# A change to a kernel

A Trainium2 kernel in Tile for eight cores. Each change is traced through the code before it is run; then its result is given, and at the end why.

## The inputs

From the reference program:

~~~python
D_MODEL = 1024
BATCH = 1
SEQ = 512
DEPTH = 1
GRID_W = 64
HEAD_DIM = 64
N_Q_HEADS = 8
N_KV_HEADS = 2
Q_PER_KV = N_Q_HEADS // N_KV_HEADS
ATTN_WIDTH = N_Q_HEADS * HEAD_DIM
KV_WIDTH = N_KV_HEADS * HEAD_DIM
Q_BLOCK = 128
ROPE_THETA = 10000.0
AXIAL_DIM = HEAD_DIM // 2
SSD_D_INNER = D_MODEL
SSD_HEADDIM = 64
SSD_HEADS = SSD_D_INNER // SSD_HEADDIM
SSD_GROUPS = 2
SSD_HEADS_PER_GROUP = SSD_HEADS // SSD_GROUPS
SSD_STATE = 128
CONV_K = 5
CHUNK = 128
CONV_CH = SSD_D_INNER + 2 * SSD_GROUPS * SSD_STATE
N_BRANCH = 2
D_FF = ((8 * D_MODEL // 3 + 255) // 256) * 256
EPS = 1e-6
IN_SPLITS = (ATTN_WIDTH, KV_WIDTH, KV_WIDTH, SSD_D_INNER, CONV_CH, 2 * SSD_HEADS, N_BRANCH * D_MODEL)
D_IN_PROJ = sum(IN_SPLITS)
kernel_name = "hybrid_gqa_ssd_gated_sandwich_block"
_drawn_inputs = setup_float32
def setup_float32(seed: int = 0) -> dict:
    key = jax.random.key(0)
    ks = jax.random.split(key, 24)
    L = DEPTH
    nrm = lambda k, shape, fan_in: jax.random.normal(k, shape, jnp.float32) * fan_in ** -0.5
    gain = lambda k, shape: 1.0 + 0.05 * jax.random.normal(k, shape, jnp.float32)
    dt0 = jnp.exp(jax.random.uniform(ks[6], (2, L, SSD_HEADS), jnp.float32, math.log(1e-3), math.log(1e-1)))
    dt_bias = dt0 + jnp.log(-jnp.expm1(-dt0))
    a_log = jnp.log(jax.random.uniform(ks[7], (2, L, SSD_HEADS), jnp.float32, 1.0, 16.0))
    return {
        "x": jax.random.normal(ks[0], (BATCH, SEQ, D_MODEL), jnp.float32),
        "w_in": nrm(ks[1], (L, D_MODEL, D_IN_PROJ), D_MODEL),
        "q_norm": gain(ks[2], (L, HEAD_DIM)),
        "k_norm": gain(ks[3], (L, HEAD_DIM)),
        "conv_w": nrm(ks[4], (L, CONV_K, CONV_CH), CONV_K),
        "conv_b": 0.02 * jax.random.normal(ks[5], (L, CONV_CH), jnp.float32),
        "dt_bias_f": dt_bias[0],
        "dt_bias_b": dt_bias[1],
        "a_log_f": a_log[0],
        "a_log_b": a_log[1],
        "d_skip": 1.0 + 0.1 * jax.random.normal(ks[8], (L, SSD_HEADS), jnp.float32),
        "ssd_norm": gain(ks[9], (L, SSD_D_INNER)),
        "w_attn_proj": nrm(ks[10], (L, ATTN_WIDTH, D_MODEL), ATTN_WIDTH),
        "w_ssd_proj": nrm(ks[11], (L, SSD_D_INNER, D_MODEL), SSD_D_INNER),
        "w_out": nrm(ks[12], (L, D_MODEL, D_MODEL), D_MODEL),
        "norm1_pre": gain(ks[13], (L, D_MODEL)),
        "norm1_post": gain(ks[14], (L, D_MODEL)),
        "norm2_pre": gain(ks[15], (L, D_MODEL)),
        "norm2_post": gain(ks[16], (L, D_MODEL)),
        "w_gate_up": nrm(ks[17], (L, D_MODEL, 2 * D_FF), D_MODEL),
        "w_down": nrm(ks[18], (L, D_FF, D_MODEL), D_FF),
    }
def setup_float32(seed=0):
    import zlib
    import numpy as np
    out = dict(_drawn_inputs(seed))
    spreads = {}
    factors = {'q_norm': 8.0, 'k_norm': 8.0, 'conv_b': 2.845}
    for name, (base, spread) in spreads.items():
        noise = np.random.default_rng([zlib.crc32(name.encode()), seed]).standard_normal(out[name].shape)
        drawn = base * np.exp(spread * noise) if base else spread * noise
        out[name] = __import__('jax').numpy.asarray(drawn.astype(out[name].dtype))
    for name, factor in factors.items():
        out[name] = (out[name] * factor).astype(out[name].dtype)
    return out
def setup_inputs():
    return {k: jnp.asarray(v).astype(jnp.bfloat16) for k, v in setup_float32(0).items()}
~~~

## The kernel

This version passes the check below.

~~~python
from contextlib import ExitStack
import numpy as np
import ml_dtypes
import concourse.bass as bass
from concourse import mybir
F32 = mybir.dt.float32
BF = mybir.dt.bfloat16
ALU = mybir.AluOpType
ACT = mybir.ActivationFunctionType
AX = mybir.AxisListType
GROUPS = [list(range(8))]
EPS = 1e-6
def input_shard_spec():
    return {}
def _consts():
    p = np.arange(128)
    mf = (p[:, None] <= p[None, :]).astype(float)
    mb = (p[:, None] >= p[None, :]).astype(float)
    sel = np.zeros((128, 4, 128))
    for h in range(4):
        sel[h * 3:h * 3 + 3, h, :] = 1.0
    inv = 10000.0 ** (-np.arange(0, 32, 2, dtype=np.float32) / 32)
    ang = np.zeros((128, 4, 2, 16), np.float32)
    for b in range(4):
        t = b * 128 + p
        ang[:, b, 0] = (t // 64).astype(np.float32)[:, None] * inv
        ang[:, b, 1] = (t % 64).astype(np.float32)[:, None] * inv
    cb = np.concatenate([np.eye(128), np.ones((128, 128)), mf, mb, 1e30 * (1 - mf), 1e30 * (1 - mb),
                         sel.reshape(128, 512)], axis=1)
    cf = np.concatenate([np.cos(ang).reshape(128, 128), np.sin(ang).reshape(128, 128)], axis=1).astype(np.float32)
    return cb.astype(ml_dtypes.bfloat16), cf
def kernel(tc, ins, outs):
    nc = tc.nc
    pe, dve, act, pool, sp = nc.tensor, nc.vector, nc.scalar, nc.gpsimd, nc.sync
    cb_np, cf_np = _consts()
    cb_d = nc.inline_tensor(cb_np, name="const_bf")
    cf_d = nc.inline_tensor(cf_np, name="const_f32")
    pid = nc.partition_id()
    grp = pid // 4
    x = ins["x"][0]
    w_in = ins["w_in"][0]
    out = outs[0][0]
    with (ExitStack() as stack, tc.sbuf_pool(name="sb", bufs=1) as sb, tc.psum_pool(name="ps", bufs=8) as ps,
          tc.manual_schedule(engines={mybir.EngineType.Activation, mybir.EngineType.PE,
                                      mybir.EngineType.DVE, mybir.EngineType.Pool,
                                      mybir.EngineType.SP})):
        def T(shape, dt, name, tag=None):
            return sb.tile(shape, dt, name=name, tag=tag or name)
        def P(shape=(128, 512), dt=F32, tag="bank"):
            return ps.tile(list(shape), dt, name=tag, tag=tag, bufs=6 if tag == "bank" else 2)
        def A():
            return P(tag="acc")
        rga = T([128, 8, 64], BF, "rga")
        rgs = T([128, 8, 64], BF, "rgs")
        ry = T([128, 8, 64], BF, "ry")
        ra = T([128, 8, 64], BF, "ra")
        hall = [T([128, 8, 2, 64], BF, f"hall{j}") for j in range(4)]
        rpart = [T([128, 8, 2 if j < 3 else 1, 64], BF, f"rpart{j}") for j in range(5)]
        rbc = [T([128, 8, 64], BF, f"rbc{j}") for j in range(2)]
        rout = [T([128, 8, 256], BF, f"rout{j}") for j in range(2)]
        shared = [rga, rgs, ry, ra] + hall + rpart + rout + rbc
        def tmp(name):
            return sb.tile([128, 512], F32, name=name, tag="tmp", bufs=4)
        zero = T([128, 512], BF, "zero")
        dve.memset(zero[:], 0.0)
        def warm(n):
            b = P()
            for _ in range(n):
                pe.matmul(b[:], lhsT=zero[:, 0:128], rhs=zero[:], start=True, stop=True)
        pr = T([64, 128], BF, "pr")
        prn = T([32, 128], BF, "prn")
        dve.memset(pr[32:64, :], 0.0)
        xs = [T([128, 1024], BF, f"x{t}", f"big{t}") for t in range(4)]
        for t in range(4):
            sp.dma_start(out=xs[t][:], in_=x[t * 128:(t + 1) * 128, :])
            if t == 0:
                sp.dma_start(out=pr[0:8, :], in_=ins["norm1_pre"][0].rearrange("(a b) -> a b", b=128))
        cb = T([128, 1280], BF, "cb")
        cf = T([128, 256], F32, "cf")
        pool.dma_start(out=cb[:, 0:256], in_=cb_d[:, 0:256])
        gqk = T([128, 2, 64], BF, "gqk")
        pool.dma_start(out=gqk[:, 0, :], in_=ins["q_norm"][0].partition_broadcast(128))
        pool.dma_start(out=gqk[:, 1, :], in_=ins["k_norm"][0].partition_broadcast(128))
        pool.dma_start(out=cf[:], in_=cf_d[:, :])
        p4 = T([128, 2, 4], BF, "p4")
        for j, nm in ((1, "a_log"), (0, "dt_bias")):
            for k, d in enumerate(["f", "b"]):
                pool.dma_start(out=p4[:, j, 2 * k:2 * k + 2],
                               in_=ins[f"{nm}_{d}"][0, bass.ds(pid * 2, 2)].partition_broadcast(128))
        cw, cbias = ins["conv_w"][0], ins["conv_b"]
        act.preload_act_table_set("natural_log_exp_and_others")
        act.dma_start(out=pr[38:58, :], in_=cw[:, 1024:1536].rearrange("t (c p) -> t c p", p=128))
        act.dma_start(out=pr[58:62, :], in_=cbias[0, 1024:1536].rearrange("(c p) -> c p", p=128))
        dsk = T([128, 1], BF, "dsk")
        for h in range(2):
            pool.dma_start(out=dsk[h * 64:(h + 1) * 64, :],
                           in_=ins["d_skip"][0, bass.ds(pid * 2 + h, 1)].partition_broadcast(64))
        def wcols(tile, dst, off, n, eng=sp):
            eng.dma_start(out=tile[:, :, dst:dst + n],
                          in_=w_in[:, bass.ds(off, n)].rearrange("(k p) c -> p k c", p=128))
        wt = T([128, 8, 196], BF, "wt")
        wx = T([128, 8, 128], BF, "wx")
        wBC = T([128, 8, 512], BF, "wBC")
        wz = T([128, 8, 128], BF, "wz")
        wga = T([128, 8, 128], BF, "wga")
        wgs = T([128, 8, 128], BF, "wgs")
        sp.dma_start(out=pr[32:37, :], in_=cw[:, bass.ds(pid * 128, 128)])
        sp.dma_start(out=pr[37:38, :], in_=cbias[:, bass.ds(pid * 128, 128)])
        wcols(wt, 0, pid * 64, 64)
        wcols(wt, 64, 512 + grp * 64, 64)
        wcols(wt, 128, 640 + grp * 64, 64)
        wcols(wt, 192, 3328 + pid * 2, 2)
        wcols(wt, 194, 3344 + pid * 2, 2)
        wcols(wBC, 0, 2816, 512)
        wcols(wx, 0, 1792 + pid * 128, 128)
        sp.dma_start(out=cb[:, 256:1280], in_=cb_d[:, 256:1280])
        for j, nm in enumerate(["norm1_post", "norm2_pre", "norm2_post", "ssd_norm"]):
            sp.dma_start(out=prn[8 * j:8 * j + 8, :], in_=ins[nm][0].rearrange("(a b) -> a b", b=128))
        wcols(wz, 0, 768 + pid * 128, 128)
        wcols(wga, 0, 3360 + pid * 128, 128)
        wcols(wgs, 0, 4384 + pid * 128, 128)
        wap = T([128, 8, 512], BF, "wap")
        wsp = T([128, 8, 1024], BF, "wsp")
        wo = T([128, 8, 1024], BF, "wo")
        wg = T([128, 8, 352], BF, "wg")
        wu = T([128, 8, 352], BF, "wu")
        wd = T([128, 3, 1024], BF, "wd")
        xo = T([64, 1024], BF, "xo")
        hold = T([1, 4], BF, "hold")
        def load_proj(after):
            sp.dma_start(out=hold[:, 0:2], in_=after)
            for j in range(2):
                sp.dma_start(out=wap[64 * j:64 * j + 64], in_=ins["w_attn_proj"][0][:, 512 * j:512 * j + 512]
                              .rearrange("(k p) c -> p k c", p=64))
            sp.dma_start(out=xo[:], in_=x[bass.ds(pid * 64, 64), :])
            sp.dma_start(out=wsp[:], in_=ins["w_ssd_proj"][0].rearrange("(k p) c -> p k c", p=128))
            sp.dma_start(out=wo[:], in_=ins["w_out"][0].rearrange("(k p) c -> p k c", p=128))
        def load_ffn(after):
            sp.dma_start(out=hold[:, 2:4], in_=after)
            wgu = ins["w_gate_up"][0]
            sp.dma_start(out=wg[:], in_=wgu[:, bass.ds(pid * 352, 352)].rearrange("(k p) c -> p k c", p=128))
            sp.dma_start(out=wu[:], in_=wgu[:, bass.ds(2816 + pid * 352, 352)].rearrange("(k p) c -> p k c", p=128))
            wdn = ins["w_down"][0]
            sp.dma_start(out=wd[:, 0:2, :],
                          in_=wdn[bass.ds(pid * 352, 256), :].rearrange("(k p) c -> p k c", p=128))
            sp.dma_start(out=wd[0:96, 2, :], in_=wdn[bass.ds(pid * 352 + 256, 96), :])
            for h in range(2):
                sp.dma_start(out=gpost[64 * h:64 * h + 64, :],
                              in_=ins["norm2_post"][0][512 * h:512 * h + 512].partition_broadcast(64))
        gpost = T([128, 512], BF, "gpost")
        ident, ones, triF, triB, bigF, bigB = (cb[:, i * 128:(i + 1) * 128] for i in range(6))
        sel = cb[0:12, 768:1280].rearrange("p (h m) -> p h m", h=4)
        cosv, sinv = (cf[:, 128 * i:128 + 128 * i].rearrange("p (b a i) -> p b a i", b=4, a=2)
                      for i in range(2))
        mhalf = T([128, 4], F32, "mhalf")
        dve.memset(mhalf[:], -0.5)
        epst = T([128, 1], F32, "epst")
        dve.memset(epst[:], EPS)
        LNEXP, SILU, EXP = "natural_log_exp_and_others", "silu_and_others", "exp_and_others"
        def rsqrt(dst, src, scale, n):
            v = sb.tile([128, 64], F32, name="rsq", tag="rsq", bufs=4)
            act.activation(v[:, 0:n], src, ACT.Ln, scale=scale, bias=epst[:])
            act.activation(dst, v[:, 0:n], ACT.Exp, scale=-0.5)
        gq = T([128, 2, 64], F32, "gq")
        pool.tensor_copy(gq[:, 0, :], gqk[:, 0, :])
        pool.tensor_scalar(gq[:, 1, :], gqk[:, 1, :], 8.0, None, ALU.mult)
        cosg = T([128, 4, 2, 64], F32, "cosg")
        sing = T([128, 4, 2, 64], F32, "sing")
        for j in range(2):
            cv, sv = (t[:, :, j, :].rearrange("p b (a h i) -> p b a h i", a=2, h=2) for t in (cosg, sing))
            gv = gq[:, j, :].rearrange("p (a h i) -> p a h i", a=2, h=2)
            for h in range(2):
                gb = [gv[:, :, q, :].unsqueeze(1).broadcast_to([128, 4, 2, 16]) for q in range(2)]
                pool.tensor_tensor(cv[:, :, :, h, :], cosv, gb[h], ALU.mult)
                pool.tensor_tensor(sv[:, :, :, h, :], sinv, gb[1 - h], ALU.mult)
        ea = T([128, 4], F32, "ea")
        ssq = T([128, 4, 2], F32, "ssq")
        sst = T([128, 4], F32, "sst")
        rst = T([128, 4], F32, "rst")
        drs = T([128, 4, 128], BF, "drs")
        warm(10)
        def squares(t):
            scr = tmp("scr")[:].bitcast(BF)
            act.activation(scr[:, 0:512], xs[t][:, 0:512], ACT.Square, accum_out=ssq[:, t, 0:1])
            dve.scalar_tensor_tensor(scr[:, 512:1024], xs[t][:, 512:1024], 1.0, xs[t][:, 512:1024],
                                     ALU.mult, ALU.mult, accum_out=ssq[:, t, 1:2])
        def scales(p):
            q = slice(2 * p, 2 * p + 2)
            dve.tensor_tensor(sst[:, q], ssq[:, q, 0], ssq[:, q, 1], ALU.add)
            rsqrt(rst[:, q], sst[:, q], 1.0 / 1024, 2)
        def diags(p):
            for t in (2 * p, 2 * p + 1):
                dve.tensor_scalar(drs[:, t, :], ident, rst[:, t:t + 1], None, ALU.mult)
        squares(0)
        squares(1)
        scales(0)
        squares(2)
        diags(0)
        g1 = T([128, 8], F32, "g1")
        tp2 = P((128, 40), BF)
        pe.transpose(tp2[:, 0:8], pr[0:8, :], ident[0:8, 0:8])
        dve.tensor_copy(g1[:], tp2[:, 0:8])
        xT = T([128, 8, 516], BF, "xT")
        dve.memset(xT[:, :, 0:2], 0.0)
        dve.memset(xT[:, :, 514:516], 0.0)
        xb = [P() for _ in range(4)] + [P(), P(), A(), A()]
        def xbank(p, k):
            return xb[4 * p + k // 2][:, (k % 2) * 256:(k % 2) * 256 + 256]
        def flip_x(p):
            for k in range(8):
                for t in range(2):
                    pe.matmul(xbank(p, k)[:, t * 128:(t + 1) * 128], lhsT=xs[2 * p + t][:, k * 128:(k + 1) * 128],
                              rhs=drs[:, 2 * p + t, :], start=True, stop=True)
        def evac_x(p, ks):
            n = slice(256 * p + 2, 256 * p + 258)
            for k in ks:
                if k % 4 < 2:
                    dve.tensor_scalar(xT[:, k, n], xbank(p, k), g1[:, k:k + 1], None, ALU.mult)
                else:
                    act.activation(xT[:, k, n], xbank(p, k), ACT.Copy, scale=g1[:, k:k + 1])
        flip_x(0)
        for _ in range(4):
            pe.matmul(xb[4][:], lhsT=zero[:, 0:128], rhs=zero[:], start=True, stop=True)
        squares(3)
        scales(1)
        evac_x(0, range(4))
        diags(1)
        evac_x(0, range(4, 8))
        flip_x(1)
        prT = T([128, 32], F32, "prT")
        tpp = tp2[:, 8:40]
        pe.transpose(tpp, pr[32:64, :], ident[32:64, 32:64])
        dve.tensor_scalar(prT[:], tpp, 0.5, None, ALU.mult)
        diagbc = T([128, 20, 128], BF, "diagbc")
        for t in range(3):
            pool.tensor_tensor(diagbc[:, 4 * t:4 * t + 4, :], ident.unsqueeze(1).broadcast_to([128, 4, 128]),
                               prT[:, 6 + 4 * t:10 + 4 * t].unsqueeze(2).broadcast_to([128, 4, 128]), ALU.mult)
        def act_diags(a, b):
            for i in range(a, b):
                act.activation(diagbc[:, i, :], ident, ACT.Copy, scale=prT[:, 6 + i:7 + i])
        evac_x(1, range(8))
        xh = T([128, 8, 68], BF, "xh")
        dve.tensor_copy(xh[:], xT[:, :, bass.ds(pid * 64, 68)])
        act.activation(ea[:], p4[:, 1, :], ACT.Exp)
        act_diags(12, 15)
        dskf = T([128, 1], F32, "dskf")
        v1 = T([128, 4, 64], BF, "v1")
        dtr = T([128, 4, 4], F32, "dtr")
        stk = T([128, 4, 384], BF, "stk")
        qb = []
        for hb in range(2):
            bk = P()
            v = bk[:, 0:392].rearrange("p (b c) -> p b c", b=2)
            for b in range(2):
                n = (2 * hb + b) * 128 + 2
                for k in range(8):
                    pe.matmul(v[:, b, :], lhsT=xT[:, k, n:n + 128], rhs=wt[:, k, :], start=(k == 0), stop=(k == 7))
            qb.append(v)
        cc = stack.enter_context(tc.collective(replica_groups=GROUPS, shared_outs=[t[:] for t in shared], sems=16))
        A2A = "R P S F -> S P R F"
        H, R_ = [], []
        def rstd(hb):
            rs = T([128, 2, 2], F32, f"rs{hb}")
            v = T([128, 2, 2], F32, f"rv{hb}")
            pool.tensor_scalar(v[:], H[hb][1][:], 64 * EPS, None, ALU.add)
            pool.tensor_tensor(rs[:], v[:], mhalf[:].rearrange("p (b j) -> p b j", b=2), ALU.pow)
            return rs
        def sumsq(hb):
            dve.tensor_reduce(H[hb][1][:], H[hb][5][:], AX.X, ALU.add)
        for hb in range(2):
            v = qb[hb]
            bs = slice(2 * hb, 2 * hb + 2)
            sq = T([128, 2, 2, 64], F32, f"sq{hb}")
            qkv = v[:, :, 0:128].rearrange("p b (j d) -> p b j d", j=2)
            act.activation(sq[:], qkv, ACT.Square)
            if hb == 0:
                act_diags(15, 20)
            t1 = T([128, 2, 2, 64], F32, f"qc{hb}")
            t2 = T([128, 2, 128], F32, f"qs{hb}")
            dve.tensor_tensor(dtr[:, bs, :], v[:, :, 192:196], p4[:, 0:1, :].broadcast_to([128, 2, 4]), ALU.add)
            dve.tensor_tensor(t1[:], qkv, cosg[:, bs], ALU.mult)
            rv, ov, gv = (t.rearrange("p b (a h i) -> p b a h i", a=4, h=2)
                          for t in (v[:, :, 0:128], t2[:], sing[:, bs].rearrange("p b j d -> p b (j d)")))
            H.append((bs, T([128, 2, 2], F32, f"ss{hb}"), t1, t2, ov, sq))
            if hb == 1:
                sumsq(1)
                R_.append(rstd(1))
            for h in range(2):
                dve.tensor_tensor(ov[:, :, :, h, :], rv[:, :, :, 1 - h, :], gv[:, :, :, h, :], ALU.mult)
            if hb == 0:
                sumsq(0)
                R_.append(rstd(0))
                diag = T([128, 5, 128], BF, "diag")
                for j in range(5):
                    dve.tensor_scalar(diag[:, j, :], ident, prT[:, j:j + 1], None, ALU.mult)
        def proj(w, b=None):
            b = b or P()
            for k in range(8):
                pe.matmul(b[:], lhsT=w[:, k, :], rhs=xT[:, k, 2:514], start=(k == 0), stop=(k == 7))
            return b
        bcp = P((128, 272))
        bcv = bcp[:].rearrange("p (c f) -> p c f", c=4)
        for c in range(4):
            for k in range(8):
                pe.matmul(bcv[:, 2 * (c % 2) + c // 2, :], lhsT=wBC[:, k, c * 128:(c + 1) * 128], rhs=xh[:, k, :],
                          start=(k == 0), stop=(k == 7))
        dt = T([128, 4, 4], F32, "dt")
        dta = T([128, 4, 4], F32, "dta")
        lndt = T([128, 4, 4], F32, "lndt")
        adt = T([128, 4, 4], F32, "adt")
        def combine(hb):
            bs, ss, t1, t2, ov, sq = H[hb]
            for h in range(2):
                dve.tensor_tensor(ov[:, :, :, h, :], t1[:].rearrange("p b j (a h i) -> p b (j a) h i", a=2, h=2)[:, :, :, h, :],
                                  ov[:, :, :, h, :], ALU.subtract if h == 0 else ALU.add)
        ubc = T([128, 4, 68], BF, "ubc")
        act.activation(dta[:], dtr[:], ACT.Abs)
        act.activation(ubc[:], bcv, ACT.Copy)
        act.activation(dta[:], dta[:], ACT.Exp, scale=-1.0)
        act.activation(dta[:], dta[:], ACT.Ln, bias=1.0)
        dve.scalar_tensor_tensor(dt[:], dtr[:], 0.0, dta[:], ALU.max, ALU.add)
        dve.tensor_scalar(lndt[:], dt[:], 1e-37, None, ALU.max)
        act.activation(lndt[:], lndt[:], ACT.Ln)
        act.preload_act_table_set(EXP)
        for hb in range(2):
            act.activation(v1[:, 2 * hb:2 * hb + 2, :], qb[hb][:, :, 128:192], ACT.Copy)
        combine(0)
        cbc = P((128, 256))
        ccv = cbc[:].rearrange("p (c f) -> p c f", c=4)
        for c in range(4):
            for t in range(5):
                d = 2 * (c % 2) + c // 2
                pe.matmul(ccv[:, d, :], lhsT=diagbc[:, 4 * t + c, :], rhs=ubc[:, d, t:t + 64],
                          start=(t == 0), stop=(t == 4))
        def split3(eng, src, nm):
            a3 = T([128, 4, 4, 3], BF, nm)
            r = [src] + [T([128, 4, 4], F32, f"{nm}r{i}") for i in range(2)]
            for i in range(3):
                eng.tensor_copy(a3[:, :, :, i], r[i][:])
                if i < 2:
                    eng.tensor_tensor(r[i + 1][:], r[i][:], a3[:, :, :, i], ALU.subtract)
            return a3
        pool.tensor_tensor(adt[:], dt[:], ea[:].unsqueeze(1).broadcast_to([128, 4, 4]), ALU.mult)
        d3 = split3(pool, adt, "d3")
        def qk_hi(hb):
            bs, ss, t1, t2, ov, sq = H[hb]
            qf = T([128, 2, 2, 64], F32, f"qf{hb}")
            dve.tensor_tensor(qf[:], t2[:].rearrange("p b (j d) -> p b j d", j=2),
                              R_[hb][:].unsqueeze(3).broadcast_to([128, 2, 2, 64]), ALU.mult)
            sv = stk[:, bs, :].rearrange("p b (j c d) -> p b j c d", j=3, c=2)
            return sv, qf
        def hi_copies(sv, qf):
            act.activation(sv[:, :, 0:3:2, 0, :], qf[:], ACT.Copy)
            act.activation(sv[:, :, 0, 1, :], qf[:, :, 0, :], ACT.Copy)
        def qk_lo(sv, qf):
            dve.tensor_tensor(sv[:, :, 1, :, :], qf[:, :, 0:1, :].broadcast_to([128, 2, 2, 64]), sv[:, :, 0, :, :],
                              ALU.subtract)
            dve.tensor_tensor(sv[:, :, 2, 1, :], qf[:, :, 1, :], sv[:, :, 2, 0, :], ALU.subtract)
        Q = [qk_hi(0)]
        pool.tensor_copy(dskf[:], dsk[:])
        ddsk = T([128, 128], BF, "ddsk")
        pool.tensor_scalar(ddsk[:], ident, dskf[:], None, ALU.mult)
        tbc = T([128, 4, 64], F32, "tbc")
        thbc = T([128, 4, 64], F32, "thbc")
        dve.tensor_tensor(tbc[:].rearrange("p (g j) f -> p g j f", g=2), ccv.rearrange("p (g j) f -> p g j f", g=2),
                          prT[:, 26:30].rearrange("p (j g) -> p g j", g=2).unsqueeze(3).broadcast_to([128, 2, 2, 64]),
                          ALU.add)
        act.activation(thbc[:], tbc[:], ACT.Tanh)
        combine(1)
        Q.append(qk_hi(1))
        sbc = T([128, 8, 2, 64], BF, "sbc")
        sb4 = sbc[:].rearrange("p (g q) j f -> p g q (j f)", g=2)
        th_, t_ = (t[:].rearrange("p (g j) f -> p g (j f)", g=2) for t in (thbc, tbc))
        dve.scalar_tensor_tensor(sb4[:, :, 0, :], th_, 1.0, t_, ALU.add, ALU.mult)
        dve.tensor_copy(sb4[:, :, 1:4, :], sb4[:, :, 0:1, :].broadcast_to([128, 2, 3, 128]))
        inc = sum(cc.remote_dma_broadcast_einops(rbc[j][:], sbc[:, :, j, :], remote_sem=cc.sems[15], rearrange=A2A)
                  for j in range(2))
        cc.wait_inc(cc.sems[15], inc, acquire=[t[:] for t in rbc])
        load_proj(sbc[0:1, 7, 0, 0:2])
        hi_copies(*Q[0])
        apos = T([128, 4, 4], F32, "apos")
        adts = T([128, 4, 4], F32, "adts")
        R = T([12, 512], BF, "R")
        abig = [T([128, 4, 128], F32, f"abig{c}", ["wx", "cosg", "sing", None][c]) for c in range(4)]
        def cumsums():
            cs = P()
            csv = cs[:, 0:48].rearrange("p (b h c) -> p b h c", b=4, h=4)
            for d, tri in ((0, triF), (1, triB)):
                h = slice(2 * d, 2 * d + 2)
                pe.matmul(csv[:, :, h, :], lhsT=tri, rhs=d3[:, :, h, :], start=True, stop=False)
                for j in range(1, 4) if d else range(3):
                    o_, n = (slice(0, j), j) if d else (slice(j + 1, 4), 3 - j)
                    pe.matmul(csv[:, o_, h, :], lhsT=ones, rhs=d3[:, j:j + 1, h, :].broadcast_to([128, n, 2, 3]),
                              start=False, stop=(j == 2 + d))
            dve.tensor_reduce(apos[:], csv, AX.X, ALU.add)
            pool.tensor_tensor(adts[:], apos[:], lndt[:], ALU.add)
            a3 = split3(pool, apos, "a3")
            return a3
        ux = T([128, 516], BF, "ux")
        pool.memset(ux[:, 0:2], 0.0)
        pool.memset(ux[:, 514:516], 0.0)
        bx = proj(wx)
        a3 = cumsums()
        hi_copies(*Q[1])
        act.activation(ux[:, 2:514], bx[:], ACT.Copy)
        for q in Q:
            qk_lo(*q)
        xc = A()
        zb = A()
        def z_proj(ks):
            for k in ks:
                pe.matmul(zb[:], lhsT=wz[:, k, :], rhs=xT[:, k, 2:514], start=(k == 0), stop=(k == 7))
        z_proj(range(4))
        for tap in range(5):
            pe.matmul(xc[:], lhsT=diag[:, tap, :], rhs=ux[:, tap:tap + 512], start=(tap == 0), stop=(tap == 4))
        tx, thx = tmp("tx"), tmp("thx")
        act.activation(tx[:], xc[:], ACT.Identity, bias=prT[:, 5:6])
        for c in (0, 2):
            pool.tensor_tensor(abig[c][:], (bigB if c >= 2 else bigF).unsqueeze(1).broadcast_to([128, 4, 128]),
                               adts[:, :, c].unsqueeze(2).broadcast_to([128, 4, 128]), ALU.subtract)
        qs = [P((128, 512), BF) for _ in range(3)]
        for b in range(4):
            n = slice(b * 128, b * 128 + 128)
            pe.transpose(qs[0][:, n], stk[:, b, 0:128], ident)
            pe.transpose(qs[1][:, n], stk[:, b, 256:384], ident)
            pe.transpose(qs[2][:, n], stk[:, b, 128:256], ident)
        QQ = T([128, 512], BF, "QQ")
        KK = T([128, 512], BF, "KK")
        QL = T([128, 512], BF, "QL")
        act.activation(KK[:], qs[1][:], ACT.Copy)
        dve.tensor_copy(QQ[:], qs[0][:])
        dve.tensor_copy(QL[:], qs[2][:])
        act.activation(thx[:], tx[:], ACT.Tanh)
        xcT = T([128, 512], BF, "xcT")
        pool.tensor_scalar(thx[:], thx[:], 1.0, None, ALU.add)
        pool.tensor_tensor(xcT[:], thx[:], tx[:], ALU.mult)
        for c in (1, 3):
            pool.tensor_tensor(abig[c][:], (bigB if c >= 2 else bigF).unsqueeze(1).broadcast_to([128, 4, 128]),
                               adts[:, :, c].unsqueeze(2).broadcast_to([128, 4, 128]), ALU.subtract)
        def rows(a3):
            rT = P((12, 512), BF)
            for b in range(4):
                pe.transpose(rT[:, b * 128:(b + 1) * 128], a3[:, b, :, :].rearrange("p h s -> p (h s)"), ident)
            dve.tensor_copy(R[:], rT[:])
        pbs = [None] * 4
        ptT = [None] * 4
        def score(b):
            n = slice(b * 128, b * 128 + 128)
            s = P()
            pe.matmul(s[:], lhsT=QQ[:, n], rhs=KK[:], start=True, stop=False)
            pe.matmul(s[:], lhsT=QL[:, n], rhs=KK[:], start=False, stop=True)
            negm = T([128, 1], F32, f"negm{b}")
            dve.tensor_reduce(negm[:], s[:], AX.X, ALU.max, negate=True)
            pb = T([128, 512], BF, f"pb{b}")
            psum = T([128, 1], F32, f"psum{b}")
            pbs[b] = pb, psum, s, negm
        def score_exp(b):
            pb, psum, s, negm = pbs[b]
            act.activation(pb[:], s[:], ACT.Exp, bias=negm[:], accum_out=psum[:])
        def soft(b):
            pb, psum = pbs[b][0:2]
            dve.reciprocal(psum[:], psum[:])
            pool.tensor_tensor(pb[:], pb[:], psum[:].broadcast_to([128, 512]), ALU.mult)
        def flip(b):
            pt_ = P((128, 1024), BF)
            for i in range(2):
                for c in range(4):
                    n = 512 * i + 128 * c
                    pe.transpose(pt_[:, n:n + 128], pbs[b + i][0][:, c * 128:(c + 1) * 128], ident)
                pT = ptT[b + i] = T([128, 512], BF, f"pT{b + i}")
                dve.tensor_copy(pT[:], pt_[:, 512 * i:512 * i + 512])
        def pv(b):
            for c in range(4):
                pe.matmul(o[0:64, b * 128:b * 128 + 128], lhsT=v1[:, c, :], rhs=ptT[b][:, c * 128:(c + 1) * 128],
                          start=(c == 0), stop=(c == 3))
        if True:
            rows(a3)
            CBs = []
            for b in range(4):
                s = P()
                pe.matmul(s[:], lhsT=rbc[0][:, 2 * b:2 * b + 2, :].rearrange("p r f -> p (r f)"),
                          rhs=rbc[1][:].rearrange("p r f -> p (r f)"), start=True, stop=True)
                t = T([128, 512], BF, f"CB{b}")
                if b % 2 == 1:
                    act.activation(t[:], s[:], ACT.Copy)
                else:
                    dve.tensor_copy(t[:], s[:])
                CBs.append(t)
            def decay(h):
                banks = []
                for d in (0, 1):
                    c = 2 * d + h
                    al = P()
                    pe.matmul(al[:], lhsT=sel[:, c, :], rhs=R[:], start=True, stop=True)
                    df = tmp("df")
                    dve.tensor_tensor(df[:], al[:], abig[c][:].rearrange("p b l -> p (b l)"), ALU.add)
                    banks.append((al, df))
                return banks
            banks0 = decay(0)
            score(0)
            score(1)
            score(2)
            score(3)
            def decays(h, banks, E):
                (bf, df), (bb, db) = banks
                ef = T([128, 512], BF, f"ef{h}", ("tbc", "thbc")[h])
                dg = E[:].rearrange("p (b f) -> p b f", b=4)[:, :, 0:128]
                def diagonal():
                    act.activation(dg, db[:].rearrange("p (b l) -> p b l", b=4), ACT.Exp, scale=-1.0)
                    act.activation(ef[:], df[:], ACT.Exp, scale=-1.0)
                    if not h:
                        add()
                def add():
                    dve.tensor_tensor(dg, dg, ef[:].rearrange("p (b l) -> p b l", b=4), ALU.add)
                if h:
                    diagonal()
                for b in range(4):
                    n = 128 * b
                    e = E[:, 512 * b:512 * b + 512]
                    if b > 0:
                        act.activation(e[:, 0:n], bb[:, 0:n], ACT.Exp, scale=-1.0, bias=adts[:, b, 2 + h:3 + h])
                    if b < 3:
                        act.activation(e[:, n + 128:512], bf[:, n + 128:512], ACT.Exp, scale=-1.0,
                                       bias=adts[:, b, h:h + 1])
                    if b == 1 and not h:
                        diagonal()
                return add
            def products(h, E):
                ms = []
                for b in range(4):
                    m = sb.tile([128, 512], BF, name="m", tag="m", bufs=4)
                    dve.tensor_tensor(m[:], E[:, 512 * b:512 * b + 512], CBs[b][:], ALU.mult)
                    ms.append(m)
                return ms
            def mix(h, ms):
                for b in range(4):
                    pe.matmul(y[64 * h:64 * h + 64, :], lhsT=xd[:, b * 128 + h * 64:b * 128 + h * 64 + 64], rhs=ms[b][:],
                              start=False, stop=(b == 3))
            def gate_act(i, b, dst):
                th = T([128, 512], BF, f"th{i}")
                act.activation(th[:], b[:], ACT.Tanh, scale=0.5)
                g = T([128, 8, 64], BF, f"g{i}")
                dve.tensor_scalar(g[:].rearrange("p s f -> p (s f)"), th[:], 0.5, 0.5, ALU.mult, ALU.add)
                inc = cc.remote_dma_broadcast_einops(dst[:], g[:], remote_sem=cc.sems[i], rearrange=A2A)
                cc.wait_inc(cc.sems[i], inc, acquire=[dst[:]])
                return g
            E0, E1 = (T([128, 2560], BF, f"E{h}", ("diagbc", "wBC")[h]) for h in range(2))
            decays(0, banks0, E0)
            z_proj(range(4, 8))
            thz = tmp("thz")
            act.activation(thz[:], zb[:], ACT.Tanh, scale=0.5)
            sz = T([128, 512], BF, "sz")
            for b in range(4):
                score_exp(b)
            ga_ = proj(wga, A())
            ms = products(0, E0)
            dve.scalar_tensor_tensor(sz[:], thz[:], 1.0, zb[:], ALU.add, ALU.mult)
            banks1 = decay(1)
            xp = P((128, 512), BF)
            for b in range(4):
                pe.transpose(xp[:, b * 128:(b + 1) * 128], xcT[:, b * 128:(b + 1) * 128], ident)
            xd = T([128, 512], BF, "xd")
            dve.tensor_copy(xd[:], xp[:])
            for b in range(4):
                soft(b)
            id32 = T([128, 128], F32, "id32")
            pool.tensor_copy(id32[:], ident)
            fold = T([128, 128], F32, "fold")
            pool.tensor_copy(fold[:], ident)
            for h in range(2):
                q = slice(64 * h, 64 * h + 64)
                pool.tensor_copy(fold[q, 64 - 64 * h:128 - 64 * h], ident[q, q])
            add1 = decays(1, banks1, E1)
            y = A()
            pe.matmul(y[:], lhsT=ddsk[:], rhs=xcT[:], start=True, stop=False)
            mix(0, ms)
            flip(0)
            gs_ = proj(wgs)
            add1()
            mix(1, products(1, E1))
            yz = T([128, 8, 64], BF, "yz", "stk")
            dve.scalar_tensor_tensor(yz[:].rearrange("p s f -> p (s f)"), y[:], 0.5, sz[:], ALU.mult, ALU.mult)
            inc = cc.remote_dma_broadcast_einops(ry[:], yz[:], remote_sem=cc.sems[3], rearrange=A2A)
            cc.wait_inc(cc.sems[3], inc, acquire=[ry[:]])
            gate_act(0, ga_, rga)
            load_ffn(gate_act(1, gs_, rgs)[0:1, 0, 0:2])
            flip(2)
            o = A()
            for b in range(4):
                pv(b)
            ao = T([64, 8, 64], BF, "ao")
            act.activation(ao[:].rearrange("p s f -> p (s f)"), o[0:64, :], ACT.Copy)
            inc = sum(cc.remote_dma_broadcast_einops(ra[64 * j:64 * j + 64], ao[:], remote_sem=cc.sems[2],
                                                     rearrange=A2A) for j in range(2))
            cc.wait_inc(cc.sems[2], inc, acquire=[ra[:]])
            def wide(t):
                return t[:].rearrange("p s f -> p (s f)")
            xoT = T([128, 8, 64], BF, "xoT", "pT1")
            tpx = P((128, 512), BF)
            for k in range(8):
                pe.transpose(tpx[:, k * 64:(k + 1) * 64], xo[:, k * 128:(k + 1) * 128], ident[0:64, 0:64])
            gT = T([128, 32], F32, "gT")
            gTb = T([128, 32], BF, "gTb")
            tpg = P((128, 32), BF)
            pe.transpose(tpg[:], prn[:], ident[0:32, 0:32])
            dve.tensor_copy(wide(xoT), tpx[:])
            dve.tensor_copy(gT[:], tpg[:])
            dve.tensor_copy(gTb[:], tpg[:])
            aps = [None, None]
            def attn_proj():
                aps[:] = [P(), P()]
                for c in range(4):
                    for k in range(8):
                        for h in range(2):
                            p_ = slice(64 * h, 64 * h + 64)
                            pe.matmul(aps[h][:, c * 64:(c + 1) * 64], lhsT=wap[p_, k, c * 128:c * 128 + 128],
                                      rhs=ra[p_, k, :], start=(k == 0), stop=(k == 7))
            attn_proj()
            def rsums(b, src, k):
                pe.matmul(b[:, 0:64], lhsT=ones, rhs=src[:, k, :], start=(k == 0), stop=(k == 7))
            def rstd_of(b, nm):
                rb = T([128, 64], BF, f"rstdb{nm}")
                rsqrt(rb[:], b[:, 0:64], 1.0 / 1024, 64)
                return rb[:].unsqueeze(1)
            def gain(c, h, src=None):
                c = c - 8 + 4 * h
                return (src or gT)[:, c:c + 4].unsqueeze(2).broadcast_to([128, 4, 64])
            def bank4(b):
                return b[:, 0:256].rearrange("p (s f) -> p s f", s=4)
            def bank3(b):
                return b[:].rearrange("p (s f) -> p s f", s=8)
            def half_(t, h):
                return t[:, 4 * h:4 * h + 4, :]
            def project(w, rhs, h, b=None, cs=range(4)):
                b = b or P()
                for c in cs:
                    for k in range(8):
                        pe.matmul(b[:, c * 64:(c + 1) * 64], lhsT=w[:, k, (4 * h + c) * 128:(4 * h + c) * 128 + 128],
                                  rhs=rhs[:, k, :], start=(k == 0), stop=(k == 7))
                return b
            B4 = [128, 4, 64]
            m1 = T([128, 8, 64], BF, "m1", "qc0")
            warm(1)
            y2 = T([128, 8, 64], BF, "y2", "QQ")
            ryg = T([128, 8, 64], BF, "ryg", "KK")
            gsr = T([128, 8, 64], BF, "gsr", "pT0")
            m2 = T([128, 8, 64], BF, "m2", "qc1")
            mx = T([128, 8, 64], BF, "mx", "qs0")
            wos = [A(), P()]
            for b in wos:
                pe.matmul(b[:, 0:256], lhsT=zero[:, 0:128], rhs=zero[:, 0:256], start=True, stop=False)
            def ssd_out(q):
                b = P((128, 128))
                for c in range(2):
                    for k in range(8):
                        n = (2 * q + c) * 128
                        pe.matmul(b[:, c * 64:(c + 1) * 64], lhsT=wsp[:, k, n:n + 128], rhs=ryg[:, k, :],
                                  start=(k == 0), stop=(k == 7))
                return b
            def mixed(q, b):
                cs = slice(2 * q, 2 * q + 2)
                dve.tensor_tensor(m2[:, cs, :], b[:].rearrange("p (s f) -> p s f", s=2), gsr[:, cs, :], ALU.mult)
                dve.tensor_tensor(mx[:, cs, :], m1[:, cs, :], m2[:, cs, :], ALU.add)
            def out_proj(q):
                for c in range(8):
                    for k in (2 * q, 2 * q + 1):
                        pe.matmul(wos[c // 4][:, (c % 4) * 64:(c % 4) * 64 + 64], lhsT=wo[:, k, c * 128:(c + 1) * 128],
                                  rhs=mx[:, k, :], start=False, stop=(k == 7 and c % 4 == 3))
            for h in range(2):
                act.activation(half_(y2, h), half_(ry, h), ACT.Square)
            act.preload_act_table_set(LNEXP)
            for h in range(2):
                dve.tensor_tensor(half_(ryg, h), half_(ry, h), gain(32, h, gTb), ALU.mult)
            for h in range(2):
                dve.tensor_tensor(half_(m1, h), bank4(aps[h]), half_(rga, h), ALU.mult)
            b = P()
            for k in range(8):
                rsums(b, y2, k)
            rsd = rstd_of(b, "s")
            sps = [ssd_out(0)]
            for h in range(2):
                dve.tensor_tensor(half_(gsr, h), half_(rgs, h), rsd.broadcast_to(B4), ALU.mult)
            mixed(0, sps[0])
            mixed(1, ssd_out(1))
            mixed(2, ssd_out(2))
            out_proj(0)
            mixed(3, ssd_out(3))
            out_proj(1)
            out_proj(2)
            out_proj(3)
            s1 = T([128, 8, 64], BF, "s1", "qs1")
            wg1 = tmp("wg1")[:].rearrange("p (s f) -> p s f", s=8)
            b = A()
            for h in range(2):
                act.activation(half_(s1, h), bank4(wos[h]), ACT.Square)
                dve.tensor_tensor(half_(wg1, h), bank4(wos[h]), gain(8, h), ALU.mult)
            for k in range(8):
                rsums(b, s1, k)
            rr = rstd_of(b, "1").broadcast_to(B4)
            warm(5)
            x1 = T([128, 8, 64], F32, "x1r", "sing")
            s2 = T([128, 8, 64], BF, "s2", "qf0")
            xg = T([128, 8, 64], BF, "xg", "sq1")
            b = A()
            for h in range(2):
                dve.tensor_tensor(half_(wg1, h), half_(wg1, h), rr, ALU.mult)
                dve.tensor_tensor(half_(x1, h), half_(wg1, h), half_(xoT, h), ALU.add)
                act.activation(half_(s2, h), half_(x1, h), ACT.Square)
                for k in range(4 * h, 4 * h + 4):
                    rsums(b, s2, k)
            for h in range(2):
                dve.tensor_tensor(half_(xg, h), half_(x1, h), gain(16, h), ALU.mult)
            rr = rstd_of(b, "2").broadcast_to([128, 2, 64])
            x1t = T([128, 512], F32, "x1t", "abig3")
            xb_ = A()
            for c in range(8):
                q = slice(64 * (c // 4), 64 * (c // 4) + 64)
                pe.matmul(xb_[q, (c % 4) * 128:(c % 4) * 128 + 128], lhsT=x1[:, c, :], rhs=id32[:], start=True, stop=True)
            warm(4)
            h2 = [T([128, 2, 64], BF, f"h2{j}") for j in range(4)]
            for j in range(4):
                dve.tensor_tensor(h2[j][:], xg[:, 2 * j:2 * j + 2, :], rr, ALU.mult)
                inc = cc.remote_dma_broadcast_einops(
                    hall[j][:].rearrange("p r k f -> p r (k f)"), h2[j][:].rearrange("p k f -> p (k f)"),
                    remote_sem=cc.sems[4 + j], repeat="R P F -> S P R F")
                cc.wait_inc(cc.sems[4 + j], inc, acquire=[hall[j][:]])
            dve.tensor_copy(x1t[:], xb_[:])
            act.preload_act_table_set(SILU)
            gu = [P() for _ in range(6)]
            def gate_up(k, m):
                n = 128 if m < 2 else 96
                for q, w in ((0, wg), (3, wu)):
                    pe.matmul(gu[q + m][0:n, :], lhsT=w[:, k, m * 128:m * 128 + n], rhs=hall[k // 2][:, :, k % 2, :],
                              start=(k == 0), stop=(k == 7))
            fa = T([128, 3, 512], BF, "fa", "stk")
            for k in range(5):
                for m in range(3):
                    gate_up(k, m)
            for m in range(3):
                for k in range(5, 8):
                    gate_up(k, m)
                n = 128 if m < 2 else 96
                sg = T([128, 512], BF, f"sg{m}", f"pb{m}")
                act.activation(sg[0:n, :], gu[m][0:n, :], ACT.Silu)
                dve.tensor_tensor(fa[0:n, m, :], gu[3 + m][0:n, :], sg[0:n, :], ALU.mult)
            act.preload_act_table_set(LNEXP)
            pt = [T([128, 8, 2, 64], BF, f"pt{j}", f"big{j}") for j in range(3)]
            pt += [T([128, 8, 1, 64], BF, f"pt{j}", ["th0", "th1"][j - 3]) for j in (3, 4)]
            def down(bk, c, m):
                n = 128 if m < 2 else 96
                pe.matmul(bk[:], lhsT=wd[0:n, m, c * 128:(c + 1) * 128], rhs=fa[0:n, m, :],
                          start=(m == 0), stop=(m == 2))
            dbs = [A(), A()] + [P() for _ in range(6)]
            pieces = [(0, 4), (1, 5), (2, 6), (3,), (7,)]
            cs_ = [c for p in pieces for c in p]
            order = ([(0, 0), (4, 0), (0, 1), (4, 1), (1, 0), (5, 0), (0, 2), (4, 2), (1, 1), (5, 1), (1, 2), (5, 2)]
                     + [(c, m) for c in cs_[4:] for m in range(3)])
            bank_of = dict(zip(cs_, dbs))
            for c, m in order:
                down(bank_of[c], c, m)
                if m < 2:
                    continue
                j = next(j for j, p in enumerate(pieces) if c in p)
                i = pieces[j].index(c)
                dst = pt[j][:, :, i, :]
                if cs_.index(c) % 2 == 0 or c == 7:
                    act.activation(dst, bank3(bank_of[c]), ACT.Copy)
                else:
                    dve.tensor_copy(dst, bank3(bank_of[c]))
                if i == len(pieces[j]) - 1:
                    inc = cc.remote_dma_broadcast_einops(
                        rpart[j][:].rearrange("p r k f -> p r (k f)"), pt[j][:].rearrange("p s k f -> p s (k f)"),
                        remote_sem=cc.sems[8 + j], rearrange=A2A)
                    cc.wait_inc(cc.sems[8 + j], inc, acquire=[rpart[j][:]])
            ssp = T([128, 4], F32, "ssp")
            dead = T([128, 512], BF, "dead", "qf1")
            fg = tmp("fg")
            tot = A()
            col = [None] * 4
            for j, p in enumerate(pieces):
                for i, c in enumerate(p):
                    q = slice(64 * (c // 4), 64 * (c // 4) + 64)
                    n = slice((c % 4) * 128, (c % 4) * 128 + 128)
                    f = col[c % 4] = col[c % 4] or P((128, 128))
                    for r in range(8):
                        pe.matmul(f[q, :], lhsT=rpart[j][:, r, i, :], rhs=ident, start=(r == 0), stop=(r == 7))
                if j == 3:
                    continue
                k = min(j, 3)
                n = slice(k * 128, k * 128 + 128)
                act.activation(dead[:, n], col[k][:], ACT.Square, accum_out=ssp[:, k:k + 1])
                dve.tensor_tensor(fg[:, n], col[k][:], gpost[:, n], ALU.mult)
                if k:
                    pe.matmul(tot[:, 0:1], lhsT=fold[:], rhs=ssp[:, k - 1:k], start=(k == 1), stop=False)
            pe.matmul(tot[:, 0:1], lhsT=fold[:], rhs=ssp[:, 3:4], start=False, stop=True)
            rr = T([128, 1], F32, "rrf")
            rsqrt(rr[:], tot[:, 0:1], 1.0 / 1024, 1)
            fo = T([128, 512], BF, "fo", "pT2")
            for j in range(2):
                n = slice(256 * j, 256 * j + 256)
                dve.scalar_tensor_tensor(fo[:, n], fg[:, n], rr[:], x1t[:, n], ALU.mult, ALU.add)
                inc = cc.remote_dma_broadcast_einops(rout[j][:], fo[:, n], remote_sem=cc.sems[13 + j],
                                                     repeat="R P F -> S P R F")
                cc.wait_inc(cc.sems[13 + j], inc, acquire=[rout[j][:]])
                for h in range(2):
                    (sp if h == 0 else act).dma_start(
                        out=out[:, 512 * h + 256 * j:512 * h + 256 * j + 256].rearrange("(r p) f -> p r f", p=64),
                        in_=rout[j][64 * h:64 * h + 64])
~~~

## The check

Each version is built for the chip and then run in the instruction-level simulator with its race detector on. The run must end, and the outputs must be finite and agree with the reference within bounds. A version can fail by a data race, a semaphore race, a deadlock, NaN or inf, wrong values, a read of memory that it has not written, or a refusal by the build. The simulator fills memory that was never written with NaN and refuses most reads of bytes that still belong to an earlier tile. Tile gives a tile its slot at its first write; tiles of one tag take their slots in the order in which the code first writes them, while other ready work may be reordered; a deadlock over slots is found when the kernel is built.

## Change 1, to the kernel above

~~~diff
--- before.py
+++ after.py
@@ -467,6 +467,7 @@
                 for c in range(4):
                     n = 512 * i + 128 * c
                     pe.transpose(pt_[:, n:n + 128], pbs[b + i][0][:, c * 128:(c + 1) * 128], ident)
+            for i in range(2):
                 pT = ptT[b + i] = T([128, 512], BF, f"pT{b + i}")
                 dve.tensor_copy(pT[:], pt_[:, 512 * i:512 * i + 512])
         def pv(b):
@@ -536,9 +537,11 @@
                 for b in range(4):
                     pe.matmul(y[64 * h:64 * h + 64, :], lhsT=xd[:, b * 128 + h * 64:b * 128 + h * 64 + 64], rhs=ms[b][:],
                               start=False, stop=(b == 3))
-            def gate_act(i, b, dst):
+            def gate_tanh(i, b):
                 th = T([128, 512], BF, f"th{i}")
                 act.activation(th[:], b[:], ACT.Tanh, scale=0.5)
+                return th
+            def gate_act(i, th, dst):
                 g = T([128, 8, 64], BF, f"g{i}")
                 dve.tensor_scalar(g[:].rearrange("p s f -> p (s f)"), th[:], 0.5, 0.5, ALU.mult, ALU.add)
                 inc = cc.remote_dma_broadcast_einops(dst[:], g[:], remote_sem=cc.sems[i], rearrange=A2A)
@@ -555,14 +558,16 @@
             ga_ = proj(wga, A())
             ms = products(0, E0)
             dve.scalar_tensor_tensor(sz[:], thz[:], 1.0, zb[:], ALU.add, ALU.mult)
+            soft(0)
+            soft(1)
             banks1 = decay(1)
             xp = P((128, 512), BF)
             for b in range(4):
                 pe.transpose(xp[:, b * 128:(b + 1) * 128], xcT[:, b * 128:(b + 1) * 128], ident)
+            soft(2)
+            soft(3)
             xd = T([128, 512], BF, "xd")
             dve.tensor_copy(xd[:], xp[:])
-            for b in range(4):
-                soft(b)
             id32 = T([128, 128], F32, "id32")
             pool.tensor_copy(id32[:], ident)
             fold = T([128, 128], F32, "fold")
@@ -575,24 +580,28 @@
             pe.matmul(y[:], lhsT=ddsk[:], rhs=xcT[:], start=True, stop=False)
             mix(0, ms)
             flip(0)
-            gs_ = proj(wgs)
-            add1()
-            mix(1, products(1, E1))
-            yz = T([128, 8, 64], BF, "yz", "stk")
-            dve.scalar_tensor_tensor(yz[:].rearrange("p s f -> p (s f)"), y[:], 0.5, sz[:], ALU.mult, ALU.mult)
-            inc = cc.remote_dma_broadcast_einops(ry[:], yz[:], remote_sem=cc.sems[3], rearrange=A2A)
-            cc.wait_inc(cc.sems[3], inc, acquire=[ry[:]])
-            gate_act(0, ga_, rga)
-            load_ffn(gate_act(1, gs_, rgs)[0:1, 0, 0:2])
             flip(2)
+            gs_ = P()
+            def gs_proj(ks):
+                for k in ks:
+                    pe.matmul(gs_[:], lhsT=wgs[:, k, :], rhs=xT[:, k, 2:514], start=(k == 0), stop=(k == 7))
+            gs_proj(range(4))
+            th0 = gate_tanh(0, ga_)
             o = A()
             for b in range(4):
                 pv(b)
+            add1()
+            mix(1, products(1, E1))
             ao = T([64, 8, 64], BF, "ao")
             act.activation(ao[:].rearrange("p s f -> p (s f)"), o[0:64, :], ACT.Copy)
             inc = sum(cc.remote_dma_broadcast_einops(ra[64 * j:64 * j + 64], ao[:], remote_sem=cc.sems[2],
                                                      rearrange=A2A) for j in range(2))
             cc.wait_inc(cc.sems[2], inc, acquire=[ra[:]])
+            gate_act(0, th0, rga)
+            yz = T([128, 8, 64], BF, "yz", "stk")
+            dve.scalar_tensor_tensor(yz[:].rearrange("p s f -> p (s f)"), y[:], 0.5, sz[:], ALU.mult, ALU.mult)
+            inc = cc.remote_dma_broadcast_einops(ry[:], yz[:], remote_sem=cc.sems[3], rearrange=A2A)
+            cc.wait_inc(cc.sems[3], inc, acquire=[ry[:]])
             def wide(t):
                 return t[:].rearrange("p s f -> p (s f)")
             xoT = T([128, 8, 64], BF, "xoT", "pT1")
@@ -615,6 +624,8 @@
                             p_ = slice(64 * h, 64 * h + 64)
                             pe.matmul(aps[h][:, c * 64:(c + 1) * 64], lhsT=wap[p_, k, c * 128:c * 128 + 128],
                                       rhs=ra[p_, k, :], start=(k == 0), stop=(k == 7))
+            gs_proj(range(4, 8))
+            load_ffn(gate_act(1, gate_tanh(1, gs_), rgs)[0:1, 0, 0:2])
             attn_proj()
             def rsums(b, src, k):
                 pe.matmul(b[:, 0:64], lhsT=ones, rhs=src[:, k, :], start=(k == 0), stop=(k == 7))
~~~

### Trace

**Step 1. The hunks.**
- `flip`: splits one loop into eight transposes into `pt_` (tag "bank"), then two DVE copies to `pT{b+i}`.
- `gate_act`: splits into `gate_tanh` (tag `th{i}`, reads a PSUM tile) and `gate_act(i, th, dst)` (tag `g{i}`, sems[i]).
- `soft`: 0 and 1 move before `decay(1)`, 2 and 3 before the `xd` copy; touches `psum`, `pb`, DVE and Pool.
- The tail: `flip(2)`, half of `gs_` (bank), `gate_tanh(0)`, `o` (acc) and `pv` now precede `add1`, `mix(1)`, `ao`, gate 0 and `yz`. Sends go in the order sems 2, 0, 3.
- `gs_proj(range(4, 8))`, gate 1 (sem 1) and `load_ffn` go just before `attn_proj()`.

**Step 2. Is `flip` still complete?** For flip(0), i=0 writes columns 0 to 511 and i=1 writes 512 to 1023 of a (128, 1024) bf16 tile, 2048 bytes, one bank. The second loop copies `pt_[:, 0:512]` to pT0 and `pt_[:, 512:1024]` to pT1. flip(2) makes pT2 and pT3. These bf16 transposes overwrite and never accumulate, and each output run is 128 elements from a 4-byte boundary. All four `ptT` entries are set before `pv(0)`.

**Step 3. Do the new names resolve?** `gate_tanh(0, ga_)` returns `th`, stored as `th0`; `gate_act(0, th0, rga)` reads `th[:]`. The second call nests `gate_tanh(1, gs_)`. `gate_act` must still return `g` for `[0:1, 0, 0:2]`; its tail is unchanged and `return g` stands in the printed function. `gs_ = P()` precedes `gs_proj`, and `o = A()` precedes `pv`. `wgs` and `xT` have tags that no later tile takes.

**Step 4. `soft` before `decay(1)`: can DVE wait on something behind it?** `dve.reciprocal(psum[:], psum[:])` needs `score_exp(b)`, ACT work. ACT order is decays(0), `thz`, score_exp 0 to 3. decays(0) reads banks0 and df, written before; score_exp needs `negm`, reduced on DVE earlier. `thz` needs `zb`, whose `z_proj(range(4, 8))` is on PE ahead of `ga_`. So the reciprocals wait only on earlier work. Then DVE writes the two `df` tiles.

The `tmp` slots: tx, thx, df, df fill four; thz takes one that the Pool product `xcT` frees. The two new `df` tiles need slots from thx, the banks0 df pair or thz. Those are released by Pool, by ACT diagonals and by `sz`, all earlier. No cycle.

soft(2) and soft(3) sit before the `xd` copy. xp waits for a score or banks0 slot, freed by ACT. The copy waits for xp, and PE's `mix(0)` waits for xd; nothing returns to PE's later work. Pool's four products precede `id32`, and `flip` reads `pb` after them by a tracked dependency.

**Step 5. The "acc" tag, two slots.** First writes in code order: zb, xc, ga_, y, o, wos[0]. xc is freed by the `tx` activation, so ga_ takes it. zb is freed by `sz`, so y takes it. Now o is first written while y is still open, with `mix(1)` to come after `pv`. Does o therefore need y's slot, a cycle on PE? It would, if ga_ were still live. But `th0 = gate_tanh(0, ga_)` is printed before `o = A()`, and it is now ga_'s only reader. That tanh follows decays(1) on ACT, which needs banks1 and their df tiles, all produced before. So o gets ga_'s slot, and y keeps its own. wos[0] needs o or y back: `ao` and `yz` precede it and wait only on `pv` and `mix(1)`.

**Step 6. The "bank" tag, six slots.** At the scores the set is two `al` of banks0 plus four `s`. decays(0) frees two, score_exp frees four. Then: al, al (decay 1), xp, pt_ (flip 0), pt_ (flip 2), gs_: exactly six. The seventh, tpx, needs one of al (ACT decays(1) plus DVE df), xp (DVE copy) or pt_ (DVE copies); each of those readers stands earlier in its queue. tpg takes another, then aps two. gs_ is released by `gate_tanh(1, gs_)`, and PE issues its second half before attn_proj. tpx is read by DVE after `yz`, which needs `mix(1)`, earlier on PE. No PE instruction waits on a release behind it.

**Step 7. Is an accumulation broken?** gs_ is split 0..3 and 4..7: k=0 has start, k=7 stop. Between come pv (acc), mix(1) (acc), tpx and tpg (other banks, as two live tiles do not share a bank). The Trainium skill's PSUM page says a `first_mm` clears only the bank that contains its output, so gs_'s bits survive. y stays open over pv: o is in the other acc slot, so pv's four starts clear only o's bank. Within o, column block b is finished at c=3 before block b+1 starts; a clear touches bits and not data. mix(1) then adds onto y[64:128], whose bits the ddsk matmul set.

**Step 8. m slots and E1.** products(1) needs four `m` slots, released by mix(0). PE runs mix(0) before flip(0). DVE's queue has the pT copies, add1 and products(1); the copies wait on flip, which follows mix(0). It resolves.

**Step 9. Reused SBUF tags.** xoT takes pT1's slot, written after `pv(1)` reads pT1; the release makes DVE wait, and pv precedes tpx on PE. gsr on pT0 and fo on pT2 come later still. yz on "stk" follows the qs transposes. pt3 and pt4 on th0 and th1 come long after both gates' readers. No tile grows.

**Step 10. Semaphores and order of sends.** sems 0, 1, 2, 3 each serve one destination once, with its own wait: ra by 2, rga by 0, ry by 3, rgs by 1. No wait was lost: the block at `sems[3]` reappears whole. Each core sends before its wait, in the same order, so no core's send stands behind a wait that needs that send. On which engine `wait_inc` sits is not printed. Readers follow: attn_proj reads ra after its wait; m1 reads rga, y2 reads ry, gsr reads rgs, each later in the code.

**Step 11. ACT tables and SP.** th0, ao, th1 all run between the EXP preload and the LNEXP preload, which follows the y2 squares. Per the ScalarE page, tanh is in `exp_and_others` and copy is in every set. th1 waits for PE's gs_proj(4..8), behind tpx and tpg, which need xo and prn, loaded earlier on SP. load_ffn's hold DMA waits on g1, after th1; xo was issued in load_proj, ahead of it. wg, wu, wd and gpost are written before their readers and share no tag.

**Step 12. Weighing.** No fault was met. The riskiest new access is o's first write while y is open; `th0 = gate_tanh(0, ga_)` ahead of `o = A()` closes it by freeing the other acc slot. The residue of doubt is the unseen placement of `wait_inc`. The forecast is that the version runs to the end with right values.

Verdict before the run: it passes the check (chance of passing: 90 in 100).

### Result

The version passed the check.

## Why change 1 passed

A near version deadlocked:

~~~text
concourse.bass_interp.DeadlockException: Deadlock detected!
Tile acc_776 (needed by I-777, InstMatmult from kernel.py::475) is waiting for a slot of tag 'acc' (without tag= or offset=, a tile's tag is its name) of pool 'ps' (bufs=2); all of that tag's slots are held by acc_683, acc_739.
If the tiles on a line above must be live at the same time, raise bufs= for their tag or give some of them another tag.
Core 0, ins I-778, InstMatmult from kernel.py::475 deadlocked waiting for instruction I-777, InstMatmult from kernel.py::475 to start in instruction I-778
[cut]
~~~

From that version to this one:

~~~diff
--- before.py
+++ after.py
@@ -538,7 +538,9 @@
                     pe.matmul(y[64 * h:64 * h + 64, :], lhsT=xd[:, b * 128 + h * 64:b * 128 + h * 64 + 64], rhs=ms[b][:],
                               start=False, stop=(b == 3))
-            def gate_act(i, b, dst):
+            def gate_tanh(i, b):
                 th = T([128, 512], BF, f"th{i}")
                 act.activation(th[:], b[:], ACT.Tanh, scale=0.5)
+                return th
+            def gate_act(i, th, dst):
                 g = T([128, 8, 64], BF, f"g{i}")
                 dve.tensor_scalar(g[:].rearrange("p s f -> p (s f)"), th[:], 0.5, 0.5, ALU.mult, ALU.add)
@@ -585,4 +587,5 @@
                     pe.matmul(gs_[:], lhsT=wgs[:, k, :], rhs=xT[:, k, 2:514], start=(k == 0), stop=(k == 7))
             gs_proj(range(4))
+            th0 = gate_tanh(0, ga_)
             o = A()
             for b in range(4):
@@ -595,4 +598,5 @@
                                                      rearrange=A2A) for j in range(2))
             cc.wait_inc(cc.sems[2], inc, acquire=[ra[:]])
+            gate_act(0, th0, rga)
             yz = T([128, 8, 64], BF, "yz", "stk")
             dve.scalar_tensor_tensor(yz[:].rearrange("p s f -> p (s f)"), y[:], 0.5, sz[:], ALU.mult, ALU.mult)
@@ -622,6 +626,5 @@
                                       rhs=ra[p_, k, :], start=(k == 0), stop=(k == 7))
             gs_proj(range(4, 8))
-            load_ffn(gate_act(1, gs_, rgs)[0:1, 0, 0:2])
-            gate_act(0, ga_, rga)
+            load_ffn(gate_act(1, gate_tanh(1, gs_), rgs)[0:1, 0, 0:2])
             attn_proj()
             def rsums(b, src, k):
~~~

The place most easily broken is the first write of `o = A()`. Tag "acc" has two slots (`bufs=6 if tag == "bank" else 2`), and two of its tiles can be live there: `ga_`, and `y`, which still needs `mix(1, products(1, E1))`, behind `pv(b)` on PE. One must be released by work that does not stand behind `o`. The line `th0 = gate_tanh(0, ga_)` does that: it is the only reader of `ga_` and stands before the `ao` copy, which reads `o`, in ACT's order, so `o` takes that slot.

The near version had `gate_act(0, ga_, rga)` as the only reader, after `gs_proj(range(4, 8))`. On ACT that tanh stood behind the `ao` copy, which reads `o`; `y`'s release stood behind `pv` on PE. The message fits: `acc_776` waits while "all of that tag's slots are held by acc_683, acc_739". Its line 475 is the matmul in `pv`, so `acc_776` is `o`, and by the code the two holders are `ga_` and `y`. Splitting `gate_act` lets the tanh move alone. The deciding rule comes from the message and the code: a tile's first write waits for a slot of its tag. Tile found this while building, so nothing reached a chip.

The trace in hindsight. The forecast was right. Step 5 decided it: `ga_` is released by `gate_tanh(0, ga_)` before `o` is first written, while `y` stays open; the near version's message bears out that reasoning. Step 6's count of six "bank" tiles (al, al, xp, two pt_, gs_) recounts correctly.

Step 10, "each serve one destination once": semaphore 2 serves `ra` with two broadcasts, `for j in range(2)`, summed into one `inc`. The same step left the engine of `wait_inc` open, and Step 12 named it as the residue of doubt. By default `cc.wait_inc` executes nothing and holds no engine; later reads and writes of the acquired buffers wait for the count. So no send could stand behind it, and the pass agrees.

To carry over. When a change moves a matmul group's first write ahead of other work, list the live tiles of its PSUM tag and check that at least one holder's last reader stands, on its engine, before anything that depends on the new tile, and needs no work that stands behind the new tile's first write.
